# A change to a kernel

A Trainium2 kernel in raw Bass. Each change is traced through the code before it is run; then its result is given, and at the end why.

## The inputs

From the reference program:

~~~python
D_MODEL = 1024
BATCH = 1
SEQ = 512
DEPTH = 2
MEM_LEN = 256
MIX_W = D_MODEL
GROUP_W = MIX_W // 4
N_FOX_HEADS = 4
N_SB_HEADS = 4
N_MLA_HEADS = 4
N_MEM_HEADS = 4
HEAD_DIM = GROUP_W // 4
MLA_Q_RANK = 256
MLA_KV_RANK = 128
MLA_NOPE = HEAD_DIM
MLA_ROPE = 32
MLA_V = GROUP_W // N_MLA_HEADS
ROPE_THETA = 10000.0
BLOCK_Q = 128
LN_EPS = 1e-5
RMS_EPS = 1e-6
FOX_FORGET_BIAS_INIT = 3.0
DEEPNORM_ALPHA = (2 * DEPTH) ** 0.25
DEEPNORM_BETA = (8 * DEPTH) ** -0.25
SPLIT_SIZES = (GROUP_W, GROUP_W, GROUP_W, N_FOX_HEADS,
               GROUP_W, GROUP_W, GROUP_W,
               MLA_Q_RANK, MLA_KV_RANK, MLA_ROPE,
               GROUP_W,
               MIX_W)
IN_COLS = sum(SPLIT_SIZES)
GRID_W = 64
CTX_LEN = 256
HEAD_DIM_2 = 64
A_Q_HEADS = 8
A_KV_HEADS = 2
A_GROUP = A_Q_HEADS // A_KV_HEADS
A_WINDOW = 128
A_BLOCK = 128
B_HEADS = 4
NA_ROWS = 8
NA_COLS = 16
C_CHANNELS = 256
C_CONV_WIDTH = 31
A_Q_W = A_Q_HEADS * HEAD_DIM_2
A_KV_W = A_KV_HEADS * HEAD_DIM_2
def setup_inputs(seed=0):
    out = dict(first_inputs(seed))
    for name, value in second_inputs(seed + 1).items():
        if name != "x":
            out[name + "_2"] = value
    return out
def setup_inputs(seed=0):
    import zlib
    import numpy as np
    out = dict(_drawn_inputs(seed))
    spreads = {}
    factors = {'mem': 3.756,
     'ln_in_g': 2.74,
     'ln_in_b': 2.899,
     'mem_ln_g': 8.0,
     'mem_ln_b': 8.0,
     'b_forget': 64.0,
     'mla_q_norm_g': 8.0,
     'w_mla_q_up': 2.838,
     'mla_kv_norm_g': 8.0,
     'w_mem_kv': 3.435,
     'ctx_2': 200.0,
     'b_mod_2': 8.0,
     'a_sink_2': 195.213,
     'nat_bias_2': 64.0,
     'conv_b_2': 8.0,
     'conv_ln_g_2': 8.0,
     'conv_ln_b_2': 44.87,
     'c_ctx_2': 4.021}
    for name, (base, spread) in spreads.items():
        noise = np.random.default_rng([zlib.crc32(name.encode()), seed]).standard_normal(out[name].shape)
        drawn = base * np.exp(spread * noise) if base else spread * noise
        out[name] = jnp.asarray(drawn.astype(out[name].dtype))
    for name, factor in factors.items():
        out[name] = (out[name] * factor).astype(out[name].dtype)
    return out
~~~

## The kernel

This version passes the check below. Parts that the changes do not touch are left out, as marked.

~~~python
from contextlib import ExitStack
import numpy as np
import concourse.bass as bass
from concourse import mybir
F32 = mybir.dt.float32
BF16 = mybir.dt.bfloat16
I32 = mybir.dt.int32
U32 = mybir.dt.uint32
ALU = mybir.AluOpType
ACT = mybir.ActivationFunctionType
AX = mybir.AxisListType.X
P = 128
D = 1024
KD = D // P
SEQ = 512
NT = SEQ // P
CTX = 256
NC = CTX // P
DEPTH = 2
HEADS = 4
HD = 64
ROPE = 32
# ... lines 23 to 31 left out
KROWS = 96
TAPS = 31
HALO = TAPS // 2
EXPERTS = 16
CAP = 2 * SEQ // EXPERTS
CAP_C = 2 * CTX // EXPERTS
RING = 12
UC = 4
# ... lines 40 to 44 left out
C_COS, C_SIN = 1280, 1280 + SEQ
C_COLMASK = 1280 + 2 * SEQ
C_END = C_COLMASK + 64
# ... lines 48 to 60 left out
def shape_constants():
# ... lines 62 to 82 left out
    half = ROPE // 2
# ... lines 84 to 94 left out
    axial = np.zeros((P, 2 * SEQ), np.float32)
# ... lines 96 to 102 left out
def build_program(nc, a, known, banks, sem_names):
    counts, marks, places, sems = {}, {}, {}, {}
    frozen = [False]
    with ExitStack() as ctx:
        def sb(name, shape, dt=F32):
            return ctx.enter_context(nc.sbuf_tensor(name, shape, dt))
        def sem(name):
            if name not in sems:
                sems[name] = ctx.enter_context(nc.semaphore(name))
            return sems[name]
        def done(name, event=None, by=1):
            if not frozen[0]:
                counts[name] = counts.get(name, 0) + by
                marks[(name, event)] = counts[name]
            return sem(name), by
        def at(name, event=None):
            return sem(name), known.get((name, event), 1)
        def emptied(job):
            for name in ("evac_act", "evac_dve"):
                if (name, job) in known:
                    return at(name, job)
            return at("evac_act", job)
# ... lines 125 to 127 left out
        turned = sb("turned", [P, KD * (SEQ + CTX)])
# ... lines 129 to 135 left out
        probs = probs_v[:, 0:4 * 640]
        v = probs_v[:, 4 * 640:4 * 640 + NT * 256].rearrange("p (t n) -> p t n", t=NT)
        const = sb("const", [P, C_END])
# ... lines 139 to 141 left out
        wkvup = sb("wkvup", [P, HEADS * 2 * HD])
# ... lines 143 to 157 left out
        grow = work[:, 2 * D:4 * D].rearrange("p (r d) -> p r d", r=2)
# ... lines 159 to 183 left out
        VC = work[:, 7744:8512].rearrange("p (t n) -> p t n", t=NC)
        def bias_of(hh):
# ... lines 186 to 193 stand in the diff
        xsT_kept = probsT_flat[:, KD * 96:2 * KD * 96].rearrange("p (k t) -> p k t", k=KD)
        ye = probs[:, 0:D]
# ... lines 196 to 200 left out
        ps = ctx.enter_context(nc.psum_tensor("ps", [P, 8, 512], F32))
        psflat = ps[:, :, :].rearrange("p b n -> p (b n)")
        def cst(o, n=P, rows=slice(0, P)):
            return const[rows, o:o + n]
        ident = cst(C_IDENT)
        masks = sb("masks", [P, 3, P], BF16)
        unit16, causal16, before16 = (masks[:, i, :] for i in range(3))
        def ctile(t):
            return t >= NT
        def res(t):
            return hc[:, t - NT, :] if ctile(t) else h[:, t, :]
        def bank_of(job):
            return banks.get(("job", job), 6)
        job_ring = [6, 7]
        bank_user = {}
        def open_job(pe, job):
            b = job_ring.pop(0)
            job_ring.append(b)
            if b in bank_user:
                pe.wait_ge(*emptied(bank_user[b]))
            bank_user[b] = job
            places[("job", job)] = b
            return b
        def wide_jobs():
            job_ring[:] = list(range(8))
# ... lines 226 to 330 left out
        def mix_out(u):
            (kind, l, part), t, hh = u
            chunk = {"fox": 0, "mla": 4, "mem": 6, "wa": 2 * part, "ca": 2 * part, "nb": 4, "cb": 4}[kind] + hh // 2
            dst = mixcT if kind in ("ca", "cb") else mixT
            return dst[:, chunk, t * P:(t + 1) * P]
        def pe_t_job(pe, job, slot_key, rhs, n, last=True):
# ... lines 337 to 343 left out
        def pe_n_job(pe, job, slot_key, lhs, tiles, last=True):
# ... lines 345 to 353 left out
        def pe_scores(pe, u):
# ... lines 355 to 358 left out
            S = s_psum(u)
# ... lines 360 to 378 left out
            for lhs, rhs, o in parts:
                mm = nc.tensor.matmul(S[:, o:o + rhs.shape[-1]], lhs, rhs, start=lhs is not unit16, stop=True,
                                      skip_group_check=True)
# ... lines 382 to 485 left out
            nc.tensor.transpose(ps[:, b, 0:P], modrow[:, :], ident).then_inc(*done("job_done", job))
# ... lines 487 to 525 left out
            nc.tensor.transpose(ps[0:EXPERTS, b, 0:P], aff[:, t, :], ident).then_inc(*done("job_done", job))
# ... lines 527 to 629 left out
            nc.tensor.matmul(ps[:, b, :], cst(C_ONE), sqT[:, 2, :], start=True, stop=True).then_inc(*done("job_done", job))
# ... lines 631 to 695 left out
            nc.tensor.matmul(ps[:, b, :], cst(C_ROTA), rt1, start=True, stop=True).then_inc(*done("job_done", job))
        def streams(l, name):
            return (0, 1) if l == 0 or name in ("ak", "av", "bk", "bv") else (0,)
# ... lines 699 to 707 left out
        def pe_second_block(pe, l):
            ht = (hT, hcT)
            def q_job(c):
                pe_t_job(pe, ("aq", l, c, 0), w1(2 + l, "aq", c), hT, SEQ, last=l > 0)
                pe_rope2(pe, l, "aq", c)
                if l == 0:
                    pe_t_job(pe, ("aq", l, c, 1), w1(2 + l, "aq", c), hcT, CTX)
            def conv_in(r):
                for name in ("a", "g"):
# ... lines 717 to 727 stand in the diff
            for r in (0, 1):
                pe_n_job(pe, ("av", l, 0, r), w1(2 + l, "av", 0), ht[r], (NT, NC)[r], last=r == 1)
# ... lines 730 to 740 left out
            for r in streams(l, "aq"):
                for c in range(2):
                    pe_t_job(pe, ("aq", l, c, r), w1(2 + l, "aq", c), ht[r], (SEQ, CTX)[r],
                             last=r == streams(l, "aq")[-1])
# ... lines 745 to 794 left out
            b = open_job(pe, job)
            rows = CAP + (CAP_C if l == 0 else 0)
            pe.wait_ge(*at("topk", l))
# ... lines 798 to 803 stand in the diff
        pairs = ([ring[:, 2 * c:2 * c + 2, :].rearrange("p a b -> p (a b)") for c in range(RING // 2)]
                 + [mixT[:, 4 * c:4 * c + 4, :].rearrange("p a b -> p (a b)") for c in range(2)]
# ... lines 806 to 810 left out
        def expert_slot(s):
            return pairs[s // 2][:, (s % 2) * D:(s % 2 + 1) * D]
        def rows_of_pair(x, k):
# ... lines 814 to 829 stand in the diff
            place = {"gate": -1, "up": 1, "down": 3}[m]
            if is_number(e) and (m == "gate" and e == 0 or m == "down" and e == EXPERTS - 1):
                place = {"gate": 0, "down": 2}[m]
            return sem("moe_k"), 3 * KD * e + (KD * (3 * EXPERTS * l + place) + k + 1)
        def nth(name, l, e, by=1):
            return sem(name), by * e + by * (EXPERTS * l + 1)
        def rounds(eng, body, first=1, last=EXPERTS - 1):
            for e in range(first):
                body(e)
            with eng.Fori(first, last) as i:
                body(i)
            for e in range(last, EXPERTS):
                body(e)
        def pairs_of_rounds(eng, body, first=2, last=EXPERTS - 2):
# ... lines 844 to 848 left out
            for e in range(last, EXPERTS):
                body(e, e % 2)
        def settled(eng, count):
# ... lines 852 to 871 stand in the diff
                            o = 64 * half + g
                            mm = nc.tensor.matmul(ps[o:o + step, dst, :], lhs[:, k, g:g + step],
                                                  w[:, half * 512:(half + 1) * 512], start=(k == 0),
                                                  stop=(k == KD - 1), skip_group_check=True)
                    if l == 0:
                        for q in range(4):
                            mm = nc.tensor.matmul(ps[32 * q:32 * q + 32, dstc, 0:256], lhs[:, k, CAP:CAP + CAP_C],
# ... lines 879 to 887 stand in the diff
            pe.wait_ge(*nth("xsT_act", l, 0))
            pe.wait_ge(*nth("xsT_dve", l, 0))
            gate(0, 0)
            pe.wait_ge(*nth("gathered", l, 1, 16))
# ... lines 892 to 898 stand in the diff
                    pe.wait_ge(*nth("gated", l, e))
                    if l == 0:
                        pe.wait_ge(*nth("gated_c", l, e))
                    gate(e + 1, 1 - odd)
                pe.wait_ge(*nth("hid", l, e))
# ... lines 904 to 908 left out
                if l == 0:
                    pe.wait_ge(*nth("hid_c", l, e))
# ... lines 911 to 914 left out
                if more_after(e, 2):
                    count = settled(pe, nth("gathered", l, e + 2, 16)[1])
                    pe.wait_ge(*emptied(("topT", l)))
                    pe.wait_ge(sem("gathered"), count)
# ... lines 919 to 936 stand in the diff
            def gated(e):
                act.wait_ge(*rows_used(l, "gate", e, KD - 1))
                if not is_number(e) or e > 0:
                    act.wait_ge(*nth("hid", l, e - 1))
                nc.scalar.activation(sig, ps[:, G, :], ACT.Silu).then_inc(sem("gated"), 1)
                if l == 0:
                    if not is_number(e) or e > 0:
                        act.wait_ge(*nth("hid_c", l, e - 1))
                    nc.scalar.activation(sigc, ps[:, GC, 0:256], ACT.Silu).then_inc(sem("gated_c"), 1)
# ... lines 946 to 948 left out
            act.wait_ge(*nth("xsT_kept", l, 0))
            modulate(1)
            def body(e):
                if more_after(e):
                    gated(e + 1)
# ... lines 954 to 961 stand in the diff
                                               ps[64 * half:64 * half + 64, Y, :], ACT.Copy)
                if l == 0:
                    for q in range(4):
                        ins = nc.scalar.activation(ye[CAP:rows, q * 256:(q + 1) * 256],
                                                   ps[32 * q:32 * q + 32, YC, 0:256], ACT.Copy)
                ins.then_inc(sem("ye_copied"), 1)
# ... lines 968 to 981 stand in the diff
            def keep(e):
                dve.wait_ge(*nth("xsT_dve", l, e))
# ... lines 984 to 995 stand in the diff
                if l == 0:
                    dve.wait_ge(*nth("gated_c", l, e))
                    nc.vector.tensor_tensor(hidc, sigc, ps[:, UC, 0:256], ALU.mult).then_inc(sem("hid_c"), 1)
                if more_after(e):
                    keep(e + 1)
                dve.wait_ge(*nth("hid_turned", l, e))
                dst = hidT.rearrange("p (a j) t -> p j a t", a=2)[:, :, :, 0:CAP]
                src = ps[:, U, :].rearrange("p (j a t) -> p j a t", j=4, a=2)
                ins = nc.vector.tensor_copy(dst, src)
                if l == 0:
                    dve.wait_ge(*nth("hid_c_turned", l, e))
                    dst = hidT.rearrange("p (a j) t -> p j a t", a=4)[:, :, :, CAP:CAP + CAP_C]
                    src = ps[:, UC, 0:256].rearrange("p (j a t) -> p j a t", j=2, a=4)
                    ins = nc.vector.tensor_copy(dst, src)
                ins.then_inc(sem("hidT"), 1)
# ... lines 1011 to 1023 stand in the diff
            dst = a["y_moe"][l]
            def gather(e):
# ... lines 1026 to 1030 left out
                nc.gpsimd.indirect_dma_start(
                    out=xs[0:rows, :], out_offset=None, in_=src,
                    in_offset=bass.IndirectOffsetOnAxis(ap=idx_at[0:rows, 0:1], axis=0)).then_inc(sem("gathered"), 16)
# ... lines 1034 to 1036 left out
            pool.wait_ge(*nth("xs_turned1", l, 0))
            gather(1)
            load_rows(("experts", l), a["ln2_g_2"][l], a["ln2_b_2"][l])
            pool.wait_ge(*nth("xs_turned1", l, 1))
            gather(2)
            def body(e):
# ... lines 1043 to 1049 stand in the diff
                count = settled(pool, nth("ye_scaled", l, e)[1])
                count_to = settled(pool, nth("idx_to", l, e)[1])
                for name, tiles in RESIDUALS.items():
                    pool.wait_ge(sem(name), 16 * sum(t < tiles_of(r) for r in range(l + 1) for t in tiles))
                pool.wait_ge(sem("idx_to"), count_to)
                pool.wait_ge(sem("ye_scaled"), count)
                nc.gpsimd.indirect_dma_start(
                    out=dst, out_offset=bass.IndirectOffsetOnAxis(ap=idx_to[0:rows, 0:1], axis=0),
                    in_=ye[0:rows, :], in_offset=None, compute_op=ALU.add).then_inc(sem("scattered"), 16)
            rounds(pool, body, last=EXPERTS - 3)
        RESIDUALS = {"residual_stored_c": (NT, NT + 1), "residual_stored_a": (0, 1), "residual_stored_b": (2, 3)}
        def residual_stored(t):
            return [name for name, tiles in RESIDUALS.items() if t in tiles][0]
# ... lines 1063 to 1065 left out
        def dve_norm_stats(dve, event, src):
            k = ln_slot[event] = ln_count[0] % 2
            ln_count[0] += 1
            st = col[:, 16 + 12 * k:28 + 12 * k].rearrange("p (c s) -> p c s", c=2)
            for c in range(2):
                ins = nc.vector.bn_stats(st[:, c, :], src[:, c * 512:(c + 1) * 512])
            ins.then_inc(*done("dve_step", ("st", event)))
            dve.wait_ge(*at("dve_step", ("st", event)))
            nc.vector.bn_aggr(col[:, 40 + 2 * k:42 + 2 * k],
                              col[:, 16 + 12 * k:28 + 12 * k]).then_inc(*done("variance", event))
        def dve_norm_centre(dve, event, src, dst, rows):
            mean = col[:, 40 + 2 * ln_slot[event]:41 + 2 * ln_slot[event]]
            dve.wait_ge(*at("variance", event))
            nc.vector.scalar_tensor_tensor(dst, src, mean, rows[0], ALU.subtract,
                                           ALU.mult).then_inc(*done("dve_step", ("ce", event)))
        def dve_norm_scale(dve, event, src, dst, rows=None, final=None):
# ... lines 1082 to 1091 left out
        def dve_norm(dve, event, src, dst, rows=None, final=None):
# ... lines 1093 to 1111 left out
        def rows_of(stage):
            return lnrow[:, 0, :], lnrow[:, 1, :]
# ... lines 1114 to 1125 left out
            if t == (0 if kind == "first" else mixer_tiles(l)[0]):
# ... lines 1127 to 1135 left out
                dve.wait_ge(*at("dve_step", ("res", job[1], mixer_tiles(l)[mixer_tiles(l).index(t) - 1], 1)))
# ... lines 1137 to 1140 left out
            nc.vector.tensor_tensor(rot_t[:, :], grow[:, r, o], src, ALU.mult).then_inc(*done("evac_dve", job))
# ... lines 1142 to 1161 left out
        def act_head(act, st, t, root=True):
# ... lines 1163 to 1165 left out
            for half in range(2):
# ... lines 1167 to 1171 left out
                if kind == "plain":
                    dst = hcT if ctile(t) else hT
                    ins = nc.scalar.activation(dst[:, 4 * half:4 * half + 4, ts], src, ACT.Copy)
                else:
# ... lines 1176 to 1180 left out
                    for c in range(4):
                        cc = 4 * half + c
                        if kind == "pre":
                            dst = (hcT if ctile(t) else hT)[:, cc, ts]
                        else:
                            dst = h2t[:, t % 2, cc, :]
# ... lines 1187 to 1224 left out
        def dve_slots(dve, l):
# ... lines 1226 to 1235 left out
            nc.vector.tensor_copy(gates[0:rows, 0:EXPERTS], ps[0:rows, b, 0:EXPERTS])
            nc.vector.tensor_copy(idxf[0:rows, 0:EXPERTS],
# ... lines 1238 to 1253 stand in the diff
            def head_begin(t):
                dve.wait_ge(*at("dve_step", ("b", (st, t))))
# ... lines 1256 to 1269 left out
        def act_moe_out(act, l):
            st, nx = ("experts", l), ("pre", l + 1)
            tiles = list(range(NT + NC)) if l == 0 else list(range(NT))
            last = l == DEPTH - 1
# ... lines 1274 to 1281 left out
        def dve_softmax(dve, ph, scale_mix, between=None):
            us = joined(ph)
            def top(u):
# ... lines 1285 to 1298 left out
                    nc.vector.tensor_reduce(rmax(u), s_psum(u), AX, ALU.max).then_inc(*done("dve_step", ("mx", u)))
# ... lines 1300 to 1302 left out
            def norm(u):
                dve.wait_ge(*at("probs", u))
                total = rsum(u)
                if has_sink(u):
                    dve.wait_ge(*at("sink_exp", u))
                    nc.vector.tensor_tensor(rmax(u), rsum(u), esink(u), ALU.add).then_inc(*done("dve_step", ("su", u)))
                    dve.wait_ge(*at("dve_step", ("su", u)))
                    total = rmax(u)
# ... lines 1311 to 1314 left out
            def leave(u):
# ... lines 1316 to 1318 left out
                dst = mix_out(u)
# ... lines 1320 to 1367 left out
        def act_heads(act, name, l, c, r, dst, scale=1.0, heads=True):
# ... lines 1369 to 1383 left out
        def dve_mod(dve, lj):
# ... lines 1385 to 1388 left out
            for r in range(2):
                o = V_BMOD + 48 * l + 4 * j
                dst = modc[:, l, 4 * j:4 * j + 4, r]
# ... lines 1392 to 1545 left out
        def dve_first_block(dve, l):
# ... lines 1547 to 1562 left out
            R, B = slice(HD, KROWS), slice(KROWS, P)
            def rotate(name, job, x):
                dve.wait_ge(*at("evac_act", job))
                nc.vector.tensor_tensor(rope_t[R, :], cst(C_SIN, SEQ, B), x[B], ALU.mult).then_inc(*done("dve_step", ("rs", l, name)))
                nc.vector.tensor_tensor(x[R], x[R], cst(C_COS, SEQ, R), ALU.mult).then_inc(*done("dve_step", ("rc", l, name)))
# ... lines 1568 to 1662 left out
        def act_conv_out(act, l, r):
            n = (SEQ, CTX)[r]
            act.wait_ge(*at("conv_normed", (l, r)))
            dst = (mixT, mixcT)[r]
# ... lines 1667 to 1679 left out
        def dve_rope(dve, l, name, c):
# ... lines 1681 to 1684 left out
            nc.vector.tensor_tensor(rt1, rt1, axial[:, 0:SEQ], ALU.mult).then_inc(*done("dve_step", ("ro", l, name, c)))
            dve.wait_ge(*at("evac_dve", job))
            dve.wait_ge(*at("dve_step", ("ro", l, name, c)))
            dst = qz if name == "aq" else kz
            for e in range(2):
                R = slice(e * HD, (e + 1) * HD)
# ... lines 1691 to 1693 left out
        axial = const[:, C_COS:C_COS + 2 * SEQ]
# ... lines 1695 to 1778 left out
        def dve_second_block(dve, l):
# ... lines 1780 to 1813 left out
            def residual(t):
# ... lines 1815 to 1830 left out
        def _(pe):
# ... lines 1832 to 1836 left out
            for l in range(DEPTH):
                pe_first_block(pe, l)
            for l in range(DEPTH):
# ... lines 1840 to 1845 stand in the diff
            act.dma_start(vec[:, :], a["vec"]).then_inc(sem("vec_landed"), 16)
            act.wait_ge(sem("vec_landed"), 16)
# ... lines 1848 to 1883 left out
        def _(pool):
# ... lines 1885 to 1941 left out
            for l in range(DEPTH):
                if l == 0:
                    pool.wait_ge(*at("mla_q", (DEPTH - 1, HEADS - 1)))
                    pool.dma_start(axial, a["axial"]).then_inc(sem("axial_landed"), 16)
# ... lines 1946 to 1951 stand in the diff
                    pool.dma_start(a["mod_rows"][l][w].rearrange("(c p) r -> p c r", p=P),
                                   modc[:, l, chunks, :]).then_inc(sem("mod_rows_stored"), 16)
                pool.dma_start(wr[:, :, :], a["w_router_2"][l].rearrange("(k p) e -> p k e", p=P)).then_inc(sem("router_landed"), 16)
                pool.wait_ge(*at("job_done", ("turn", ("pre", l), NT + NC - 1, 1)))
                nc.gpsimd.memset(hp[:, :, 0:HALO], 0.0)
                nc.gpsimd.memset(hp[:, :, HALO + SEQ:SEQ + 2 * HALO], 0.0).then_inc(*done("halo", (l, 0)))
                if l == 0:
                    nc.gpsimd.memset(hpc[:, :, 0:HALO], 0.0)
                    nc.gpsimd.memset(hpc[:, :, HALO + CTX:CTX + 2 * HALO], 0.0).then_inc(*done("halo", (l, 1)))
# ... lines 1961 to 1970 left out
                for hh in range(HEADS):
# ... lines 1972 to 1979 left out
                    nc.gpsimd.tensor_tensor(rows14, rows14, cst(C_COLMASK, 64).unsqueeze(1).broadcast_to([P, 14, 64]),
                                            ALU.add).then_inc(*done("bias_ready", (l, hh)))
# ... lines 1982 to 1984 left out
                for t in mixer_tiles(l):
                    st = ("route", l)
                    pool.wait_ge(*at("tile_ready", (st, t)))
                    pool.dma_start(a["x_norm"][l][t * P:(t + 1) * P, :], xt[:, t % 2, :]).then_inc(sem("x_norm_stored"), 16)
# ... lines 1989 to 1996 stand in the diff
        @block.sync
        def _(sp_):
            for t in range(NT):
                sp_.dma_start(h[:, t, :], a["x"][t * P:(t + 1) * P, :]).then_inc(sem(f"x_landed{t}"), 16)
                if t == 0:
                    sp_.dma_start(lnrow[:, 0, :], a["ln_in_g"].partition_broadcast(P)).then_inc(sem("in_rows_landed"), 16)
                    sp_.dma_start(lnrow[:, 1, :], a["ln_in_b"].partition_broadcast(P)).then_inc(sem("in_rows_landed"), 16)
                    sp_.dma_start(const[:, 0:C_COS], a["const"][:, 0:C_COS]).then_inc(sem("const_landed"), 16)
            sp_.dma_start(const[:, C_COS:C_END], a["const"][:, C_COS:C_END]).then_inc(sem("const_rest_landed"), 16)
            sp_.dma_start(grow[:, 0, :], a["mem_ln_g"].partition_broadcast(P)).then_inc(sem("mem_rows_landed"), 16)
            sp_.dma_start(grow[:, 1, :], a["mem_ln_b"].partition_broadcast(P)).then_inc(sem("mem_rows_landed"), 16)
            for t in (NT, NT + 1):
                sp_.dma_start(hc[:, t - NT, :], a["mem"][(t - NT) * P:(t - NT + 1) * P, :]).then_inc(sem(f"x_landed{t}"), 16)
            mods = iter(mod_order)
            for l in range(DEPTH):
                for item in first_block_slots(l):
                    if item == "mod":
                        for _ in range(3):
                            ml, j = next(mods)
                            for q in range(4):
# ... lines 2017 to 2030 stand in the diff
                old_keys = [last_in_slot(s) for s in range(RING)]
                for s in range(0, EXPERT_SLOTS + TWICE_SLOTS, 2):
# ... lines 2033 to 2037 left out
                def residual_out(name):
                    return sem(name), 16 * sum(t < tiles_of(r) for r in range(l + 1) for t in RESIDUALS[name])
                def slot_free(s):
# ... lines 2041 to 2044 left out
                        sp_.wait_ge(*at("job_done", ("out", ("mixer", l), mixer_tiles(l)[-1], 1)))
# ... lines 2046 to 2050 left out
                        sp_.wait_ge(*at("job_done", ("route", ("route", l), mixer_tiles(l)[-1])))
# ... lines 2052 to 2055 left out
                    elif s == HC:
                        if l == 0:
                            sp_.wait_ge(*residual_out("residual_stored_c"))
                        else:
                            sp_.wait_ge(*at("tile_ready", (("pre", l), NT + NC - 1)))
                    elif s == WORK:
                        sp_.wait_ge(*heads_done)
                    elif s == H:
                        sp_.wait_ge(*residual_out("residual_stored_a"))
                    elif s == H + 2:
                        sp_.wait_ge(*residual_out("residual_stored_b"))
                def load(m, e, odd, ks, first=False):
                    base_e = settled(sp_, e - m)
# ... lines 2069 to 2079 stand in the diff
                        else:
                            src = w[l, bass.ds(base_e + m, 1), rows, :].rearrange("o (p j) n -> (o p) (j n)", j=2)
                        sp_.dma_start(pairs[s // 2], src).then_inc(sem(f"slot{s}"), 16)
                load(0, 0, 0, (0, 2, 4, 6), first=True)
                load(0, 1, 1, (0, 2), first=True)
# ... lines 2085 to 2109 stand in the diff
            sp_.wait_ge(sem("out_stored"), 16 * NT)
    return marks, places, list(sems)
# ... lines 2112 to 2118 stand in the diff
        out[k] = f[k]
    out["x"], out["mem"], out["ctx_2"] = f["x"][0], f["mem"][0], f["ctx_2"][0]
    vec = np.zeros((P, V_END), np.float32)
# ... lines 2122 to 2130 left out
    both = np.stack([f["c_2"][0], f["c_ctx_2"]])
# ... lines 2132 to 2156 left out
~~~

## The check

Each version is built for the chip and then run in the instruction-level simulator with its race detector on. The run must end, and the outputs must be finite and agree with the reference within bounds. A version can fail by a data race, a semaphore race, a deadlock, NaN or inf, wrong values, a read of memory that it has not written, or a refusal by the build. The simulator fills memory that was never written with NaN and refuses most reads of bytes that still belong to an earlier tile.

## Change 1, to the kernel above

~~~diff
--- before.py
+++ after.py
@@ -186,8 +186,14 @@
             return work[:, hh * D:(hh + 1) * D]
         probsT_flat = probsT[:, :, :, :].rearrange("p a b q -> p (a b q)")
         affT = probsT_flat[0:EXPERTS, 0:SEQ + CTX]
-        topv = probs[0:EXPERTS, D:D + P]
-        topf = probs[0:EXPERTS, D + P:D + 2 * P]
+        topv = probs[0:EXPERTS, D:D + 96]
+        topf = probs[0:EXPERTS, D + 96:D + 192]
+        topd = probsT_flat[0:EXPERTS, 0:4 * P].rearrange("p (a n) -> p a n", a=4)
+        dup = sb("dup", [P, 4, EXPERTS])
+        tokens = wkvup
+        onehot = (turned[:, 4608:5120], probs[:, 512:1024])
+        y_half = (turned[:, 4096:4608], probs[:, 0:512])
+        onehot_c, y_quarter = turned[:, 5120:5376], turned[:, 5376:5632]
         topi = sb("topi", [EXPERTS, 96], U32)
         xs = turned[:, 0:D]
         xsT = turned[:, D:D + KD * 96].rearrange("p (k t) -> p k t", k=KD)
@@ -717,11 +723,15 @@
                     for c in range(2):
                         pe_t_job(pe, (name, l, c, r), w1(2 + l, name, c), ht[r], (SEQ, CTX)[r],
                                  last=r == streams(l, "a")[-1])
-            wide_jobs()
+            if l == 0:
+                wide_jobs()
+            else:
+                job_ring[:] = [6, 7, 0, 1]
             pe.wait_ge(*emptied(("turn", ("pre", l), NT - 1, 1)))
             conv_in(0)
             for t in range(NT, NT + NC):
                 pe_head(pe, ("pre", l), t)
+            wide_jobs()
             pe.wait_ge(*emptied(("turn", ("pre", l), NT + NC - 1, 1)))
             if l == 0:
                 conv_in(1)
@@ -798,6 +808,12 @@
             nc.tensor.transpose(ps[0:rows, b, 0:EXPERTS], topv[:, 0:rows], ident[0:EXPERTS, 0:EXPERTS])
             nc.tensor.transpose(ps[0:rows, b, EXPERTS:2 * EXPERTS], topf[:, 0:rows],
                                 ident[0:EXPERTS, 0:EXPERTS]).then_inc(*done("job_done", job))
+            job = ("dupT", l)
+            b = open_job(pe, job)
+            pe.wait_ge(*at("top_dup", l))
+            for i in range(4 if l == 0 else 2):
+                mm = nc.tensor.transpose(ps[:, b, i * EXPERTS:(i + 1) * EXPERTS], topd[:, i, :], ident[0:EXPERTS, 0:EXPERTS])
+            mm.then_inc(*done("job_done", job))
             pe_experts(pe, l)
         EXPERT_SLOTS = 3 * KD
         TWICE_SLOTS = KD + 4
@@ -814,16 +830,16 @@
             return x.rearrange("p (a x j) -> p a j x", a=KD // 2, j=2)[:, k // 2, k % 2, :]
         def is_number(e):
             return isinstance(e, int)
-        def taken_twice(m, k):
-            return m == 0 or m == 1 and k < 4
-        def slot_of(m, odd, k):
-            if taken_twice(m, k) and not odd:
+        def taken_twice(l, m, k):
+            return m == 0 or m == 1 and k < 4 and l == 0
+        def slot_of(l, m, odd, k):
+            if taken_twice(l, m, k) and not odd:
                 return EXPERT_SLOTS + KD * m + k
             return KD * m + k
         def slot_landed(l, m, e, odd, k):
-            s = slot_of(m, odd, k)
+            s = slot_of(l, m, odd, k)
             first = banks.get(("moe_slot", l, s), 0) + 16
-            if taken_twice(m, k):
+            if taken_twice(l, m, k):
                 return sem(f"slot{s}"), 8 * e + (first - 8 * odd)
             return sem(f"slot{s}"), 16 * e + first
         def rows_used(l, m, e, k):
@@ -852,20 +868,59 @@
             return count if is_number(count) else eng.compute_val(count)
         def more_after(e, n=1):
             return not is_number(e) or e + n < EXPERTS
+        def expert_banks(l):
+            return (2, 3, 4, 5, 6, 7) if l == 0 else (2, 3, None, None, 1, None)
+        def xs_bank(l, hb, c, rows):
+            b, o = (hb, c * 96) if l == 0 else (0, (4 * hb + c) * CAP)
+            return ps[:, b, o:o + rows]
+        def sum_banks(l, t):
+            b = 4 * l + 2 * (t % 2)
+            return b, b + 1
+        def y_gated(l, e):
+            return sem("y_gated"), e * l + (1 + 2 * l)
+        def added(l, e, t):
+            return sem("added"), 4 * e + (t + 1)
+        def combined(l, e, t):
+            return sem("combined"), 4 * e * l + (6 * l + t + 1)
         def pe_experts(pe, l):
             rows = CAP + (CAP_C if l == 0 else 0)
-            G, U, GC, UC, Y, YC = 2, 3, 4, 5, 6, 7
+            G, U, GC, UC, Y, YC = expert_banks(l)
             def turn_xs(e):
                 for hb in range(2):
                     for c in range(4):
-                        mm = nc.tensor.transpose(ps[:, hb, c * 96:c * 96 + rows], rows_of_pair(xs[0:rows, :], 4 * hb + c),
+                        mm = nc.tensor.transpose(xs_bank(l, hb, c, rows), rows_of_pair(xs[0:rows, :], 4 * hb + c),
                                                  ident[0:rows, 0:rows])
                     mm.then_inc(sem(f"xs_turned{hb}"), 1)
-            def product(m, e, odd, lhs, dst, dstc, ks):
+            def combine(e, t):
+                for half in range(2):
+                    R = slice(64 * half, 64 * half + 64)
+                    mm = nc.tensor.matmul(ps[:, sum_banks(l, t)[half], :], onehot[l][R, t * P:(t + 1) * P], y_half[l][R, :],
+                                          start=not (is_number(e) and e == EXPERTS - 1), stop=True, skip_group_check=True)
+                mm.then_inc(sem("combined"), 1)
+            def combine_last():
+                e = EXPERTS - 1
+                for t in range(NT):
+                    if t >= 2:
+                        pe.wait_ge(*at("dve_step", ("ce", (("experts", l), t - 2))))
+                    if l == 0:
+                        pe.wait_ge(sem(f"y_landed{t}"), 16)
+                    elif t == 0:
+                        pe.wait_ge(*added(l, e - 1, NT - 1))
+                    for half in range(2):
+                        nc.tensor.matmul(ps[:, sum_banks(l, t)[half], :], ident, h[:, t, half * 512:(half + 1) * 512],
+                                         start=True, stop=False, skip_group_check=True)
+                    pe.wait_ge(*y_gated(l, e))
+                    combine(e, t)
+            def product(m, e, odd, lhs, dst, dstc, ks, between=None):
                 for k in ks:
                     if k % 2 == 0:
                         pe.wait_ge(*slot_landed(l, m, e, odd, k))
-                    w = expert_slot(slot_of(m, odd, k))
+                    elif m == 1 and between:
+                        if k == 1:
+                            pe.wait_ge(*y_gated(l, e - 1))
+                        if k > 4 or not is_number(e) or e > 1:
+                            pe.wait_ge(*added(l, e - 1, k // 2 - 2))
+                    w = expert_slot(slot_of(l, m, odd, k))
                     step = 32 if l == 0 else CAP
                     for half in range(2):
                         for g in range(0, CAP, step):
@@ -879,9 +934,11 @@
                                                   w[:, q * 256:(q + 1) * 256], start=(k == 0), stop=(k == KD - 1),
                                                   skip_group_check=True)
                     mm.then_inc(sem("moe_k"), 1)
+                    if between and k % 2:
+                        between(k // 2)
             def gate(e, odd):
                 product(0, e, odd, xsT, G, GC, range(KD))
-            pe.wait_ge(*emptied(("topT", l)))
+            pe.wait_ge(*emptied(("dupT", l)))
             pe.wait_ge(*emptied(("grow", l, 1, 1 if l == 0 else 0, 1)))
             pe.wait_ge(*nth("gathered", l, 0, 16))
             turn_xs(0)
@@ -892,7 +949,8 @@
             turn_xs(1)
             def body(e, odd):
                 pe.wait_ge(*nth("xsT_kept", l, e))
-                product(1, e, odd, xsT_kept, U, UC, range(KD))
+                behind = l > 0 and (not is_number(e) or e > 0)
+                product(1, e, odd, xsT_kept, U, UC, range(KD), (lambda t: combine(e - 1, t)) if behind else None)
                 if more_after(e):
                     pe.wait_ge(*nth("xsT_act", l, e + 1))
                     pe.wait_ge(*nth("xsT_dve", l, e + 1))
@@ -919,18 +977,29 @@
                     turn_xs(e + 2)
                 pe.wait_ge(*nth("hidT", l, e))
                 if not is_number(e) or e > 0:
-                    pe.wait_ge(*nth("ye_copied", l, e - 1))
+                    pe.wait_ge(*(nth("ye_copied", l, e - 1) if l == 0 else y_gated(l, e - 1)))
                 product(2, e, odd, hidT, Y, YC, range(KD))
             pairs_of_rounds(pe, body)
+            combine_last()
+            job_ring[:] = [6, 7]
+        def pe_combine_context(pe):
+            pe.wait_ge(sem("y_gated"), 2)
+            pe.wait_ge(*at("dve_step", ("ce", (("experts", 0), NT - 1))))
+            for t in range(NC):
+                for q in range(4):
+                    R = slice(32 * q, 32 * q + 32)
+                    mm = nc.tensor.matmul(ps[:, 2 + q, t * 256:(t + 1) * 256], onehot_c[R, t * P:(t + 1) * P],
+                                          y_quarter[R, :], start=True, stop=True, skip_group_check=True)
+                mm.then_inc(sem("combined"), 1)
         def experts_act(act, l):
             rows = CAP + (CAP_C if l == 0 else 0)
-            G, U, GC, UC, Y, YC = 2, 3, 4, 5, 6, 7
+            G, U, GC, UC, Y, YC = expert_banks(l)
             def modulate(e):
                 act.wait_ge(*nth("xs_turned0", l, e))
                 for c in range(4):
                     for r in range(2 if l == 0 else 1):
                         o, n = ((0, CAP), (CAP, CAP_C))[r]
-                        ins = nc.scalar.activation(xsT[:, c, o:o + n], ps[:, 0, c * 96 + o:c * 96 + o + n],
+                        ins = nc.scalar.activation(xsT[:, c, o:o + n], xs_bank(l, 0, c, rows)[:, o:o + n],
                                                    ACT.Identity, bias=modp[:, l, 0, c, r:r + 1],
                                                    scale=modp[:, l, 1, c, r:r + 1])
                 ins.then_inc(sem("xsT_act"), 1)
@@ -954,8 +1023,10 @@
                 if more_after(e, 2):
                     act.wait_ge(*nth("xsT_kept", l, e + 1))
                     modulate(e + 2)
+                if l > 0 or is_number(e) and e == EXPERTS - 1:
+                    return
                 act.wait_ge(*rows_used(l, "down", e, KD - 1))
-                if l > 0 or not is_number(e) or e > 0:
+                if not is_number(e) or e > 0:
                     act.wait_ge(*nth("scattered", l, e - 1, 16))
                 for half in range(2):
                     ins = nc.scalar.activation(ye[0:CAP, half * 512:(half + 1) * 512],
@@ -968,14 +1039,14 @@
             rounds(act, body, last=EXPERTS - 2)
         def experts_dve(dve, l):
             rows = CAP + (CAP_C if l == 0 else 0)
-            G, U, GC, UC, Y, YC = 2, 3, 4, 5, 6, 7
+            G, U, GC, UC, Y, YC = expert_banks(l)
             def modulate(e):
                 dve.wait_ge(*nth("xs_turned1", l, e))
                 for c in range(4, 8):
                     for r in range(2 if l == 0 else 1):
                         o, n = ((0, CAP), (CAP, CAP_C))[r]
                         ins = nc.vector.tensor_scalar(xsT[:, c, o:o + n],
-                                                      ps[:, 1, (c - 4) * 96 + o:(c - 4) * 96 + o + n],
+                                                      xs_bank(l, 1, c - 4, rows)[:, o:o + n],
                                                       modp[:, l, 1, c, r:r + 1], modp[:, l, 0, c, r:r + 1],
                                                       ALU.mult, ALU.add)
                 ins.then_inc(sem("xsT_dve"), 1)
@@ -984,12 +1055,46 @@
                 dve.wait_ge(*nth("xsT_act", l, e))
                 nc.vector.tensor_copy(xsT_kept[:, :, 0:rows], xsT[:, :, 0:rows]).then_inc(sem("xsT_kept"), 1)
             dve.wait_ge(sem("modp_landed"), 32 * (l + 1))
+            dve.wait_ge(sem("tokens_landed"), 16)
             modulate(0)
             keep(0)
             dve.wait_ge(*nth("xsT_kept", l, 0))
             modulate(1)
             dve.wait_ge(*emptied(("grow", l, 1, 1 if l == 0 else 0, 1)))
+            def column(i, R, e):
+                return dup[R, i, e:e + 1] if is_number(e) else dup[R, i, bass.ds(e, 1)]
+            def gate_outputs(e):
+                whole = slice(0, P)
+                if l > 0 and (not is_number(e) or e > 0):
+                    dve.wait_ge(*combined(l, e - 1, NT - 1))
+                nc.vector.tensor_scalar(onehot[l], tokens[:, :], column(1, whole, e), column(0, whole, e), ALU.is_equal, ALU.mult)
+                if l == 0:
+                    nc.vector.tensor_scalar(onehot_c, tokens[:, 0:CTX], column(3, whole, e), column(2, whole, e),
+                                            ALU.is_equal, ALU.mult)
+                dve.wait_ge(*rows_used(l, "down", e, KD - 1))
+                for half in range(2):
+                    R = slice(64 * half, 64 * half + 64)
+                    ins = nc.vector.tensor_tensor(y_half[l][R, :], grow[R, 0, half * 512:(half + 1) * 512], ps[R, Y, :], ALU.mult)
+                ins.then_inc(sem("y_gated"), 1)
+                if l == 0:
+                    for q in range(4):
+                        R = slice(32 * q, 32 * q + 32)
+                        ins = nc.vector.tensor_tensor(y_quarter[R, :], grow[R, 1, q * 256:(q + 1) * 256],
+                                                      ps[R, YC, 0:256], ALU.mult)
+                    ins.then_inc(sem("y_gated"), 1)
+            def add_outputs(e):
+                for t in range(NT):
+                    if is_number(e) and e == 0:
+                        dve.wait_ge(*at("residual", (l, t)))
+                    dve.wait_ge(*combined(l, e, t))
+                    b = sum_banks(l, t)[0]
+                    if not is_number(e) or e > 0:
+                        dve.wait_ge(*added(l, e - 1, t))
+                    nc.vector.tensor_tensor(h[:, t, :].rearrange("p (a n) -> p a n", a=2), h[:, t, :].rearrange("p (a n) -> p a n", a=2),
+                                            ps[:, b:b + 2, :], ALU.add).then_inc(sem("added"), 1)
             def body(e):
+                if l > 0 and (not is_number(e) or e > 0):
+                    add_outputs(e - 1)
                 dve.wait_ge(*rows_used(l, "up", e, KD - 1))
                 dve.wait_ge(*nth("gated", l, e))
                 nc.vector.tensor_tensor(hid, sig, ps[:, U, :], ALU.mult).then_inc(sem("hid"), 1)
@@ -1011,13 +1116,16 @@
                 if more_after(e, 2):
                     dve.wait_ge(*nth("xsT_kept", l, e + 1))
                     modulate(e + 2)
+                if l > 0 or is_number(e) and e == EXPERTS - 1:
+                    gate_outputs(e)
+                    return
                 dve.wait_ge(*nth("ye_copied", l, e))
                 for r in range(2 if l == 0 else 1):
                     R = (slice(0, CAP), slice(CAP, rows))[r]
                     g = gates[R, e:e + 1] if is_number(e) else gates[R, bass.ds(e, 1)]
                     ins = nc.vector.scalar_tensor_tensor(ye[R, :], ye[R, :], g, grow[R, r, :], ALU.mult, ALU.mult)
                 ins.then_inc(sem("ye_scaled"), 1)
-            rounds(dve, body, last=EXPERTS - 2)
+            rounds(dve, body, first=1 + l, last=EXPERTS - 2)
         def experts_pool(pool, l, load_rows):
             rows = CAP + (CAP_C if l == 0 else 0)
             src = a["x_norm"][l]
@@ -1043,7 +1151,9 @@
                 if more_after(e, 3):
                     pool.wait_ge(*nth("xs_turned1", l, e + 2))
                     gather(e + 3)
-                if not is_number(e) or e > 0 or l > 0:
+                if l > 0 or is_number(e) and e == EXPERTS - 1:
+                    return
+                if not is_number(e) or e > 0:
                     pool.wait_ge(*nth("scattered", l, e - 1, 16))
                 col_e = idx[0:rows, e:e + 1] if is_number(e) else idx[0:rows, bass.ds(e, 1)]
                 nc.gpsimd.tensor_copy(idx_to[0:rows, :], col_e).then_inc(sem("idx_to"), 1)
@@ -1238,16 +1348,38 @@
                                   ps[0:rows, b, EXPERTS:2 * EXPERTS]).then_inc(*done("evac_dve", job))
             dve.wait_ge(*at("evac_dve", job))
             nc.vector.tensor_copy(idx[0:rows, 0:EXPERTS], idxf[0:rows, 0:EXPERTS]).then_inc(*done("idx", l))
+            for r in streams(l, "a"):
+                S, n = ((slice(0, CAP), CAP), (slice(CAP, CAP + CAP_C), CAP_C))[r]
+                for i, top in enumerate((topv, topi)):
+                    ins = nc.vector.tensor_copy(topd[:, 2 * r + i, :].rearrange("p (a n) -> p a n", n=n),
+                                                top[:, S].unsqueeze(1).broadcast_to([EXPERTS, P // n, n]))
+            ins.then_inc(*done("top_dup", l))
+            job = ("dupT", l)
+            n = 4 if l == 0 else 2
+            dve.wait_ge(*at("job_done", job))
+            nc.vector.tensor_copy(dup[:, 0:n, :], ps[:, bank_of(job), 0:n * EXPERTS].rearrange("p (a n) -> p a n", a=n)
+                                  ).then_inc(*done("evac_dve", job))
         def dve_moe_out(dve, l):
             st, nx = ("experts", l), ("pre", l + 1)
             tiles = list(range(NT + NC)) if l == 0 else list(range(NT))
             last = l == DEPTH - 1
             def begin(t):
-                dve.wait_ge(sem(f"y_landed{t}"), 16 * (l + 1))
                 if t == 0:
                     dve.wait_ge(sem("rows_landed"), rows_landed(st))
-                dve_norm_stats(dve, (st, t), res(t))
-                dve_norm_centre(dve, (st, t), res(t), res(t), rows_of(st))
+                dve.wait_ge(*combined(l, EXPERTS - 1, t))
+                if ctile(t):
+                    dve.wait_ge(sem(f"y_landed{t}"), 16)
+                    quarters = res(t).rearrange("p (a n) -> p a n", a=4)
+                    nc.vector.tensor_tensor(quarters, quarters, ps[:, 2:6, (t - NT) * 256:(t - NT + 1) * 256],
+                                            ALU.add).then_inc(*done("dve_step", ("sum", (st, t))))
+                    dve.wait_ge(*at("dve_step", ("sum", (st, t))))
+                    dve_norm_stats(dve, (st, t), res(t))
+                    dve_norm_centre(dve, (st, t), res(t), res(t), rows_of(st))
+                else:
+                    b = sum_banks(l, t)[0]
+                    total = psflat[:, b * 512:(b + 2) * 512]
+                    dve_norm_stats(dve, (st, t), total)
+                    dve_norm_centre(dve, (st, t), total, res(t), rows_of(st))
             def end(t):
                 dve_norm_scale(dve, (st, t), res(t), res(t), rows_of(st),
                                final=("out_ready", t) if last else ("dve_step", ("b", (st, t))))
@@ -1840,6 +1972,8 @@
                 if l > 0:
                     for t in range(NT):
                         pe_head(pe, ("pre", l), t)
+                        if t == 1:
+                            pe_combine_context(pe)
                 pe_second_block(pe, l)
         @block.scalar
         def _(act):
@@ -1946,6 +2080,8 @@
                     pool.wait_ge(*at("job_done", ("memv", DEPTH - 1, 1)))
                     for t in range(NC):
                         pool.dma_start(hc[:, t, :], a["ctx_2"][t * P:(t + 1) * P, :]).then_inc(sem("ctx_landed"), 16)
+                if l == 0:
+                    pool.dma_start(tokens[:, :], a["tokens"]).then_inc(sem("tokens_landed"), 16)
                 pool.wait_ge(*at("modulation", (l, 9)))
                 for w in range(2):
                     chunks = slice(24 + 8 * w, 32 + 8 * w)
@@ -1989,8 +2125,9 @@
                     n_stored[0] += 16
                     marks[("x_norm_stored", st, t)] = n_stored[0]
                     nc.gpsimd.tensor_scalar(res(t), res(t), ALPHA, None, ALU.mult).then_inc(*done("residual", (l, t)))
-                    pool.wait_ge(*at("residual", (l, t)))
-                    pool.dma_start(a["y_moe"][l][t * P:(t + 1) * P, :], res(t)).then_inc(sem(residual_stored(t)), 16)
+                    if l == 0:
+                        pool.wait_ge(*at("residual", (l, t)))
+                        pool.dma_start(a["y_moe"][l][t * P:(t + 1) * P, :], res(t)).then_inc(sem(residual_stored(t)), 16)
                     pool.wait_ge(sem("x_norm_stored"), n_stored[0])
                 marks[("x_norm_stored_all", l)] = n_stored[0]
                 experts_pool(pool, l, load_rows)
@@ -2017,14 +2154,12 @@
                                 load_slot(sp_, ("mod", ml, 4 * j + q), w_cols(a["w_mod_2"], ml, (4 * j + q) * P))
                     else:
                         load_slot(sp_, *item)
-            def moe_reload(l):
-                sp_.wait_ge(*nth("scattered", l, EXPERTS - 1, 16))
-                for t in range(NT + NC if l == 0 else NT):
-                    sp_.dma_start(res(t), a["y_moe"][l][t * P:(t + 1) * P, :]).then_inc(sem(f"y_landed{t}"), 16)
+            def moe_reload():
+                sp_.wait_ge(*nth("scattered", 0, EXPERTS - 2, 16))
+                for t in range(NT + NC):
+                    sp_.dma_start(res(t), a["y_moe"][0][t * P:(t + 1) * P, :]).then_inc(sem(f"y_landed{t}"), 16)
             for l in range(DEPTH):
                 for n, item in enumerate(second_block_slots(l)):
-                    if l > 0 and n == RING:
-                        moe_reload(l - 1)
                     load_slot(sp_, *item)
                 while len(slot_keys) % RING:
                     slot_keys.append(None)
@@ -2069,11 +2204,11 @@
                     w = (a["w_gate_2"], a["w_up_2"], a["w_down_2"])[m]
                     name = ("gate", "up", "down")[m]
                     for k in ks:
-                        s = slot_of(m, odd, k)
+                        s = slot_of(l, m, odd, k)
                         if first:
                             slot_free(s)
                         else:
-                            sp_.wait_ge(*rows_used(l, name, e - (2 if taken_twice(m, k) else 1), k + 1))
+                            sp_.wait_ge(*rows_used(l, name, e - (2 if taken_twice(l, m, k) else 1), k + 1))
                         rows = slice(k * P, (k + 2) * P)
                         if is_number(e):
                             src = w[l, e, rows, :].rearrange("(p j) n -> p (j n)", j=2)
@@ -2085,25 +2220,30 @@
                 load(2, 0, 0, (0, 2), first=True)
                 load(1, 0, 0, (4, 6), first=True)
                 load(0, 1, 1, (4, 6), first=True)
-                load(1, 1, 1, (0, 2), first=True)
-                load(1, 0, 0, (0,), first=True)
-                load(2, 0, 0, (4, 6), first=True)
-                load(1, 0, 0, (2,), first=True)
+                if l == 0:
+                    load(1, 1, 1, (0, 2), first=True)
+                    load(1, 0, 0, (0,), first=True)
+                    load(2, 0, 0, (4, 6), first=True)
+                    load(1, 0, 0, (2,), first=True)
+                else:
+                    load(1, 0, 0, (0, 2), first=True)
+                    load(2, 0, 0, (4, 6), first=True)
                 load(0, 2, 0, (0, 2, 4, 6))
                 def body(e, odd):
                     if more_after(e):
-                        load(1, e + 1, 1 - odd, (4, 6))
-                    if more_after(e, 2):
+                        load(1, e + 1, 1 - odd, (4, 6) if l == 0 else (0, 2, 4, 6))
+                    if more_after(e, 2) and l == 0:
                         load(1, e + 2, odd, (0, 2))
                     if more_after(e, 3):
                         load(0, e + 3, 1 - odd, (0, 2, 4, 6))
                     if more_after(e):
                         load(2, e + 1, 1 - odd, (0, 2, 4, 6))
                 pairs_of_rounds(sp_, body, last=EXPERTS - 4)
+                if l == 0:
+                    moe_reload()
                 for s in range(0, RING, 2):
                     slot_uses[s] += EXPERTS // 2
                 slot_keys.extend(("moe_end", l, s) for s in range(RING))
-            moe_reload(DEPTH - 1)
             for t in range(NT):
                 sp_.wait_ge(*at("out_ready", t))
                 sp_.dma_start(a["out"][t * P:(t + 1) * P, :], h[:, t, :]).then_inc(sem("out_stored"), 16)
@@ -2112,7 +2252,7 @@
 def program_inputs(inputs):
     f = {k: np.ascontiguousarray(np.asarray(x)) for k, x in inputs.items()}
     const, axial = shape_constants()
-    out = {"const": const, "axial": axial}
+    out = {"const": const, "axial": axial, "tokens": np.tile(np.arange(SEQ, dtype=np.float32), (P, 1))}
     for k in ("ln_in_g", "ln_in_b", "mem_ln_g", "mem_ln_b", "w_in", "w_mla_q_up", "w_mla_kv_up", "w_mem_kv", "w_out",
               "ln_g", "ln_b", "w_mod_2", "w_in_2", "w_out_2", "ln1_g_2", "ln1_b_2", "w_router_2", "w_gate_2", "w_up_2",
               "w_down_2", "ln2_g_2", "ln2_b_2"):
~~~

### Trace

1. Hunks in order.
   - Views: `topv`/`topf` shrink to 96 columns. New `topd` (probsT_flat 0:512), `dup`, `tokens` (= `wkvup`), `onehot`, `y_half`, `onehot_c` and `y_quarter` (turned 4096:5632, probs 0:1024).
   - Block-1 convolution: job ring [6,7,0,1], widened later.
   - New job `dupT`, four or two transposes.
   - `taken_twice`/`slot_of` gain `l`; in layer 1 the up rows use slots 8 to 15 only.
   - `expert_banks`, `xs_bank` and `sum_banks`: layer 1 has G=2, U=3, Y=1, xs in bank 0, sums in 4..7.
   - PE: `combine`, `combine_last`, `pe_combine_context`; semaphores `y_gated`, `added`, `combined`.
   - ACT, DVE and Pool: scatter only for layer 0, experts 0..14; `gate_outputs` and `add_outputs` on DVE.
   - `dve_slots` fills `topd` and `dup`; `dve_moe_out` reads PSUM sums.
   - Pool loads tokens. SP reloads after scatter 14. Loads are reordered, and an input `tokens` is added.

2. Duplicated indices. `topd` row 2r+i holds the 64 values twice, or the 32 four times. After the transpose, partition 64*half+g has slot g, which matches `ps[64*half...]` of Y. `column(1)` is the index and `column(0)` the weight, so `onehot` is right. Is `dup` ordered before `gate_outputs` on the same DVE? PE waits `emptied(("dupT", l))` before `turn_xs(0)`, and DVE waits `xs_turned1`; this closes through PE. `topd` lies over `affT`, but DVE first waited on `topT`, which follows `topk`. Closed.

3. Semaphore counts. In layer 0 `y_gated` rises twice; `y_gated(1, e)` = e+3, so expert 0 gives 3. `combined`: layer 0 gives 4+2 = 6, and layer 1 expert e tile t is 4e+6+t+1, so 7 first. `added(1, 14, 3)` = 60 = 15 experts times 4. All agree.

4. Layer-1 combine pipeline. In `product(1, e)`, k=1 waits `y_gated(e-1)` and `added(e-1, -2)` = 4(e-1)-1, which is the add of expert e-2 tile 2, the last reader of banks 4 and 5. k=5 waits `added(e-1, 0)`. DVE's `body(e)` starts with `add_outputs(e-1)`, which needs `combined(e-1, 0)`, given after k=1. Could PE and DVE wait on each other? For e=1: DVE ends `gate_outputs(0)`, PE combines tiles 0 and 1, DVE adds them, and PE passes k=5 and k=7. A middle trip (e=7) is the same. At e=15 the last adds are for expert 14, and `combine_last` waits `added` 60. No cycle.

5. Overwrites. `gate_outputs(e)` waits `combined(e-1, 3)` before writing `onehot`. The down product waits `y_gated(e-1)` before writing bank 1. `h` is added in place, ordered by `added(e-1, t)`, and the first pass waits `residual`. Layer 1 no longer calls slots 32 and 34, the extra pair of up slots. Whether those slots are `h`, and whether HC is used by expert 15 while layer 0 reloads `hc`, stands in omitted lines; not guessed.

6. `combine_last`. `ident` times `h` starts the bank, and the one-hot product has `start=False` for expert 15, so it accumulates. Tile t≥2 waits `ce` of t-2. For layer 0, `y_landed{t}` follows scatter 14; PE needs nothing from SP beyond that, and SP's expert loads are already issued. Closed.

7. Loads of layer 1. PE consumes up e, gate e+1, down e. SP issues up e+1 after up e, gate e+3 after gate e+1, down e+1 after down e. The first loads hold up 0 and gates 0 to 2; `body(0)` loads up 1. No deadlock. `slot_uses` is off by eight for slots 8 and 10 after layer 1, but nothing is loaded later.

8. Layer-1 xs bank. Before, half 0 went to bank 0 and half 1 to bank 1. Now `(0, (4 * hb + c) * CAP)` puts both in bank 0: columns 0..255 and 256..511. PE does `mm.then_inc(sem(f"xs_turned{hb}"), 1)` after each half, with no wait between. ACT waits only `nth("xs_turned0", l, e)` and reads bank 0, all 128 partitions, while PE still writes the four transposes of half 1 there. DVE waits only `xs_turned1` and reads bank 0 while ACT may be reading its four pieces. Is there any other wait between these? ACT's `modulate(e+2)` also waits `xsT_kept` e+1 and DVE's waits the same; neither names the other's modulate or `xs_turned1` on ACT. The columns differ, so no byte overlaps. The Trainium skill's page on PSUM nevertheless states that two engines on one bank and quadrant collide whatever the address, reads against reads included, with wrong data read. All four quadrants are shared here. Not closed.

9. The same pattern in the context sums. `pe_combine_context` increments `combined` after t=0 and at once writes t=1 into columns 256:512 of banks 2..5. DVE's `begin(NT)` needs `combined` 5 and reads columns 0:256 of `ps[:, 2:6, ...]`. Nothing makes that DVE read wait for 6, nor makes PE's t=1 wait for the read. A second possible meeting in a bank, with disjoint columns.

10. Place of `pe_combine_context`. After the head of tile 1 PE waits `ce` of tile 3. DVE's `begin(3)` needs `combined` 4, already given. The visible waits show no cycle. The ring [6,7,0,1] keeps banks 2..5 away from conv jobs until the last context turn is emptied. Bank 7 (YC) is read before DVE's later norm, on which the first head depends. Closed.

11. Operands. `add_outputs`, `y_half` and the norm each take one PSUM input, as the PSUM page requires. Partition starts 0/32/64/96 match. `dup` adds 256 bytes. `tokens` overwrites `wkvup` after `mla_q` and `memv`; the last reader's line is left out. DVE waits `tokens_landed`.

12. Weighing. Arithmetic, counts and cycles close. What stays open is bank 0 in layer 1: PE writes beside ACT's read, then ACT beside DVE, with no ordering, for all experts; the context sums come second. A check of bytes alone would not see it, which leaves real room for a pass. Taken by the bank rule, the forecast is a PSUM bank conflict first met in layer 1's `turn_xs(0)`.

Verdict before the run: it fails with a data race (chance of passing: 47 in 100).

### Result

The version failed with a data race.

~~~text
PsumBankConflict: PSUM bank conflict (core 0): DVE READ(ps) and the earlier PE WRITE(ps) both use PSUM bank 2, partitions 0-31, and nothing orders them: the earlier instruction is PE instruction #7252 and engine DVE is only synchronized with PE instructions through #7251.
Prior Instruction I-6890 :  PE Matmult out=[dt.float32@ps_set+1280:[[4096, 128], [1, 256]]] in=[dt.float32@turned_set+5376:[[6144, 32], [1, 256]], dt.float32@turned_set+5248:[[6144, 32], [1, 128]]] start_tensor_calc=True stop_tensor_calc=True tile_size=(32, 128) tile_position=(0, 0) 
Current Instruction I-15095 : DVE TensorTensor wait:S[y_landed4]>=16 out=[dt.float32@hc_set:[[2048, 128], [1, 1024]]] in=[dt.float32@hc_set:[[2048, 128], [1, 1024]], dt.float32@ps_set+1024:[[4096, 128], [512, 4], [1, 256]]] op=AluOpType.add  update:S[dve_step]++1
~~~

## Trying a fix

Step 9: PE #7252 writes `ps` offset 1280, bank 2 column 256, the t=1 context sum; DVE, synchronized through #7251, reads from offset 1024. Context adds must await `combined` 6. Step 8's bank 0 needs order too: ACT after `xs_turned1`, DVE after `xsT_act`.

~~~diff
--- before.py
+++ after.py
@@ -996,5 +996,5 @@
             G, U, GC, UC, Y, YC = expert_banks(l)
             def modulate(e):
-                act.wait_ge(*nth("xs_turned0", l, e))
+                act.wait_ge(*nth("xs_turned0" if l == 0 else "xs_turned1", l, e))
                 for c in range(4):
                     for r in range(2 if l == 0 else 1):
@@ -1043,4 +1043,6 @@
             def modulate(e):
                 dve.wait_ge(*nth("xs_turned1", l, e))
+                if l > 0:
+                    dve.wait_ge(*nth("xsT_act", l, e))
                 for c in range(4, 8):
                     for r in range(2 if l == 0 else 1):
@@ -1367,5 +1369,5 @@
                 if t == 0:
                     dve.wait_ge(sem("rows_landed"), rows_landed(st))
-                dve.wait_ge(*combined(l, EXPERTS - 1, t))
+                dve.wait_ge(*combined(l, EXPERTS - 1, NT + NC - 1 if ctile(t) else t))
                 if ctile(t):
                     dve.wait_ge(sem(f"y_landed{t}"), 16)
~~~

Both context sums are complete before DVE reads either, and PE's second tile waits for no DVE read. In layer 1, bank 0 passes from PE to ACT to DVE, and PE writes it again only after both. ACT's `modulate(e)` never waits for DVE's `modulate(e)`, so no cycle arises. Layer 1's combine pipeline and weight slots have not run yet; a fault there, partly in left-out lines, is the remaining risk. Chance of passing: 77 in 100.

The patched version passed the check.

The pass confirms the context wait and shows that the combine pipeline, the sums in layer 1 and the new weight slots end with values in bounds; it was not run on a chip. The patch cures the fault. It gives up DVE's add of tile 4 beside PE's t=1 matmuls and, in layer 1, ACT's and DVE's overlapped `modulate`. The bank 0 hunks rest on the code: no run tested them alone.

## Why change 1 failed

The deciding rule is that two engines in one PSUM bank and quadrant must be ordered, even at disjoint columns. It comes from the PSUM page of the Trainium skill, which says that reads that collide mostly return wrong data; by that page a chip can read wrong data when the accesses overlap in time.

The earlier kernel had no such read: context outputs went through the scatter and `y_landed`, and its layer 1 kept ACT's half of `xs` in bank 0 and DVE's in bank 1.

The trace in hindsight. The forecast of a data race was right, but its leading cause was not the one reported; steps 8 and 9 hold, and step 9 had the exact pair and the counts.

Step 12 is false in "first met in layer 1's `turn_xs(0)`" and "the context sums come second". `pe_combine_context` is called at `t == 1` of the `("pre", l)` heads, before `pe_second_block` and so before layer 1's experts.

Step 8's bank 0 conflict was not reached in the failing run, and the patched version orders it, so no run showed it; the printed waits and the bank rule support it. The result settles the doubt that disjoint columns might pass the check.

To carry over. When a matmul loop signals once per tile and its tiles share PSUM banks and quadrants, check that each reader on another engine is ordered against every tile written there, not only its own columns: either the reader waits for the write, as in the patch, or the write waits for the reader. Check two engines that read one bank and quadrant in the same way, and rank several such faults by the order of calls.
